# A change to a kernel

A Trainium2 kernel in Tile. Each change is traced through the code before it is run; then its result is given, and at the end why.

## The reference

~~~python
import jax, jax.numpy as jnp
from jax import lax
import numpy as np
D_MODEL = 1024
BATCH = 1
SEQ = 2048
DEPTH = 1
HEAD_A = 64
N_HEADS_A = 8
C_A = N_HEADS_A * HEAD_A
R_DECAY = 64
R_ICLR = 64
R_VRES = 32
GN_EPS = HEAD_A * 1e-5
C_B = 512
CONV_W = 3
C_C = 512
POOL_WINDOWS = (2, 4, 8, 16)
N_POOL_GROUPS = 4
G_C = C_C // N_POOL_GROUPS
N_BRANCH = 3
BRANCH_W = 512
NORM_EPS = 1e-6
N_RWKV_IN = 4 * C_A + R_DECAY + R_ICLR
N_CONV_IN = 4 * C_B
N_POOL_IN = 2 * C_C
N_GATE_IN = N_BRANCH * D_MODEL
N_IN = N_RWKV_IN + N_CONV_IN + N_POOL_IN + N_GATE_IN
kernel_name = 'hybrid_rwkv7_shortconv_pool_gated_parallel'
def rms_norm(x, g):
    xf = x.astype(jnp.float32)
    y = xf * lax.rsqrt(jnp.mean(xf * xf, axis=-1, keepdims=True) + NORM_EPS)
    return (y * g.astype(jnp.float32)).astype(x.dtype)
def token_shift(p, mu):
    p_prev = jnp.pad(p, ((0, 0), (1, 0), (0, 0)))[:, :-1]
    return p + (p_prev - p) * mu
def _rwkv7_step(state, inp):
    r_t, w_t, k_t, v_t, a_t, b_t = inp
    sa = jnp.einsum('bhvk,bhk->bhv', state, a_t)
    state = (state * w_t[:, :, None, :] + sa[..., None] * b_t[:, :, None, :]
             + v_t[..., None] * k_t[:, :, None, :])
    y_t = jnp.einsum('bhvk,bhk->bhv', state, r_t)
    return state, y_t
def rwkv7_branch(p_rwkv, w0, w_up, a0, a_up, k_k, k_a, r_k, gn_w, gn_b, v_first, vres):
    bsz, slen, _ = p_rwkv.shape
    dt = p_rwkv.dtype
    f32 = jnp.float32
    r, k, v, z, wd, ad = jnp.split(
        p_rwkv, [C_A, 2 * C_A, 3 * C_A, 4 * C_A, 4 * C_A + R_DECAY], axis=-1)
    w = -jax.nn.softplus(-(w0 + jnp.tanh(wd) @ w_up).astype(f32)) - 0.5
    v_layer = v
    if vres is not None:
        vd, v0, v_up = vres
        v = v + (v_first - v) * jax.nn.sigmoid(v0 + vd @ v_up)
    a = jax.nn.sigmoid(a0 + ad @ a_up)
    heads = lambda t: t.reshape(bsz, slen, N_HEADS_A, HEAD_A).astype(f32)
    kk = heads(k * k_k)
    kk = kk / jnp.maximum(jnp.sqrt(jnp.sum(kk * kk, axis=-1, keepdims=True)), 1e-12)
    k = k * (1 + (a - 1) * k_a)
    rh, kh, vh, ah = heads(r), heads(k), heads(v), heads(a)
    decay = heads(jnp.exp(-jnp.exp(w)))
    seq_major = lambda t: jnp.transpose(t, (1, 0, 2, 3))
    state0 = jnp.zeros((bsz, N_HEADS_A, HEAD_A, HEAD_A), f32)
    _, y = lax.scan(_rwkv7_step, state0,
                    (seq_major(rh), seq_major(decay), seq_major(kh), seq_major(vh),
                     seq_major(-kk), seq_major(kk * ah)))
    y = jnp.transpose(y, (1, 0, 2, 3))
    mean = jnp.mean(y, axis=-1, keepdims=True)
    var = jnp.mean(jnp.square(y - mean), axis=-1, keepdims=True)
    y = ((y - mean) * lax.rsqrt(var + GN_EPS)).reshape(bsz, slen, C_A)
    y = y * gn_w.astype(f32) + gn_b.astype(f32)
    bonus = jnp.sum(rh * kh * r_k.astype(f32), axis=-1, keepdims=True) * vh
    y = y + bonus.reshape(bsz, slen, C_A)
    out = y.astype(dt) * jax.nn.silu(z)
    return out, v_layer
def short_conv_branch(p_conv, conv_w):
    b, c, u, z = jnp.split(p_conv, 4, axis=-1)
    cu = c * u
    y = lax.conv_general_dilated(
        cu, conv_w[:, None, :], window_strides=(1,), padding=[(CONV_W - 1, 0)],
        dimension_numbers=('NWC', 'WIO', 'NWC'), feature_group_count=C_B)
    return b * y * jax.nn.silu(z)
def pool_branch(p_pool, pool_w, pool_scale):
    u, z = jnp.split(p_pool, 2, axis=-1)
    bsz, slen, _ = u.shape
    f32 = jnp.float32
    ug = u.reshape(bsz, slen, N_POOL_GROUPS, G_C).astype(f32)
    csum = jnp.cumsum(ug, axis=1)
    t = jnp.arange(1, slen + 1, dtype=f32)
    outs = []
    for gi, win in enumerate(POOL_WINDOWS):
        cg = csum[:, :, gi]
        prev = jnp.pad(cg, ((0, 0), (win, 0), (0, 0)))[:, :slen]
        cnt = jnp.minimum(t, float(win))[None, :, None]
        outs.append((cg - prev) / cnt - ug[:, :, gi])
    pooled = jnp.stack(outs, axis=2)
    mixed = jnp.einsum('bsgc,gcd->bsgd', pooled, pool_w.astype(f32)).reshape(bsz, slen, C_C)
    return (mixed * pool_scale.astype(f32)).astype(u.dtype) * jax.nn.silu(z)
def setup_inputs(seed: int = 0) -> dict:
    key = jax.random.key(seed)
    ks = iter(jax.random.split(key, 32))
    nrm = lambda shape, scale: scale * jax.random.normal(next(ks), shape, jnp.float32)
    uni = lambda shape, lo, hi: jax.random.uniform(next(ks), shape, jnp.float32, lo, hi)
    L = DEPTH
    Lv = DEPTH - 1
    return {
        'x': nrm((BATCH, SEQ, D_MODEL), 1.0),
        'pre_norm_w': 1.0 + nrm((L, D_MODEL), 0.1),
        'post_norm_w': 1.0 + nrm((L, D_MODEL), 0.1),
        'w_in': nrm((L, D_MODEL, N_IN), D_MODEL ** -0.5),
        'mu_shift': uni((L, N_RWKV_IN), 0.0, 1.0),
        'rwkv_w0': uni((L, C_A), -6.0, -1.0),
        'rwkv_w_up': nrm((L, R_DECAY, C_A), 0.1 * R_DECAY ** -0.5),
        'rwkv_a0': nrm((L, C_A), 0.1),
        'rwkv_a_up': nrm((L, R_ICLR, C_A), R_ICLR ** -0.5),
        'rwkv_k_k': 0.85 + nrm((L, C_A), 0.05),
        'rwkv_k_a': 1.0 + nrm((L, C_A), 0.05),
        'rwkv_r_k': nrm((L, N_HEADS_A, HEAD_A), 0.1),
        'rwkv_gn_w': 1.0 + nrm((L, C_A), 0.1),
        'rwkv_gn_b': nrm((L, C_A), 0.02),
        'vres_down': nrm((Lv, D_MODEL, R_VRES), D_MODEL ** -0.5),
        'vres_mu': uni((Lv, R_VRES), 0.0, 1.0),
        'vres_v0': nrm((Lv, C_A), 0.1),
        'vres_up': nrm((Lv, R_VRES, C_A), R_VRES ** -0.5),
        'conv_w': nrm((L, CONV_W, C_B), CONV_W ** -0.5),
        'pool_w': nrm((L, N_POOL_GROUPS, G_C, G_C), G_C ** -0.5),
        'pool_scale': 1.0 + nrm((L, C_C), 0.1),
        'w_branch': nrm((L, N_BRANCH, BRANCH_W, D_MODEL), BRANCH_W ** -0.5),
        'w_out': nrm((L, D_MODEL, D_MODEL), D_MODEL ** -0.5),
    }
def reference(x, pre_norm_w, post_norm_w, w_in, mu_shift, rwkv_w0, rwkv_w_up, rwkv_a0,
              rwkv_a_up, rwkv_k_k, rwkv_k_a, rwkv_r_k, rwkv_gn_w, rwkv_gn_b, vres_down,
              vres_mu, vres_v0, vres_up, conv_w, pool_w, pool_scale, w_branch, w_out):
    bsz, slen, _ = x.shape
    v_first = None
    for l in range(DEPTH):
        h = rms_norm(x, pre_norm_w[l])
        if l == 0:
            w_cat = w_in[l]
        else:
            w_cat = jnp.concatenate([w_in[l], vres_down[l - 1]], axis=1)
        p = h @ w_cat
        p_rwkv, p_conv, p_pool, p_gate = jnp.split(
            p[..., :N_IN],
            [N_RWKV_IN, N_RWKV_IN + N_CONV_IN, N_RWKV_IN + N_CONV_IN + N_POOL_IN], axis=-1)
        p_rwkv = token_shift(p_rwkv, mu_shift[l])
        if l == 0:
            vres = None
        else:
            vres = (token_shift(p[..., N_IN:], vres_mu[l - 1]), vres_v0[l - 1], vres_up[l - 1])
        y_a, v_layer = rwkv7_branch(p_rwkv, rwkv_w0[l], rwkv_w_up[l], rwkv_a0[l], rwkv_a_up[l],
                                    rwkv_k_k[l], rwkv_k_a[l], rwkv_r_k[l], rwkv_gn_w[l],
                                    rwkv_gn_b[l], v_first, vres)
        if l == 0:
            v_first = v_layer
        y_b = short_conv_branch(p_conv, conv_w[l])
        y_c = pool_branch(p_pool, pool_w[l], pool_scale[l])
        ys = jnp.stack([y_a, y_b, y_c], axis=0)
        proj = jnp.einsum('nbsc,ncd->nbsd', ys, w_branch[l])
        gates = jax.nn.sigmoid(p_gate.reshape(bsz, slen, N_BRANCH, D_MODEL))
        merged = jnp.einsum('bsnd,nbsd->bsd', gates, proj)
        out = merged @ w_out[l]
        x = x + rms_norm(out, post_norm_w[l])
    return x
_drawn_inputs = setup_inputs
def setup_inputs(seed=0):
    import zlib
    import numpy as np
    out = dict(_drawn_inputs(seed))
    spreads = {}
    factors = {'rwkv_w_up': 33.002, 'rwkv_a0': 4.165, 'rwkv_k_k': 8.262, 'rwkv_gn_b': 7.843}
    for name, (base, spread) in spreads.items():
        noise = np.random.default_rng([zlib.crc32(name.encode()), seed]).standard_normal(out[name].shape)
        drawn = base * np.exp(spread * noise) if base else spread * noise
        out[name] = __import__('jax').numpy.asarray(drawn.astype(out[name].dtype))
    for name, factor in factors.items():
        out[name] = (out[name] * factor).astype(out[name].dtype)
    return out
~~~

## The kernel

This version passes the check below. Parts that the changes do not touch are left out, as marked.

~~~python
import math
from contextlib import ExitStack
import concourse.bass as bass
import concourse.tile as tile
from concourse import mybir
from concourse.masks import make_identity
from concourse._compat import with_exitstack
F32 = mybir.dt.float32
F32R = mybir.dt.float32r
BF16 = mybir.dt.bfloat16
AF = mybir.ActivationFunctionType
ALU = mybir.AluOpType
AX = mybir.AxisListType
PSUM = bass.MemoryType.PSUM
P = 128
D = 1024
T = 2048
TH = 1024
BLK = 512
HK = 4
OPS = ("B11", "B21", "T2", "T1", "T3", "B22", "T4")
NB = TH // BLK
KT = D // P
C_A = 512
NCT = 4
N_RWKV = 4 * C_A + 128
# ... lines 27 to 45 left out
def trunk_kernel(ctx, tc, x, pre_norm_w, post_norm_w, w_in, mu_shift, rwkv_w0, rwkv_w_up,
                 rwkv_a0, rwkv_a_up, rwkv_k_k, rwkv_k_a, rwkv_r_k, rwkv_gn_w, rwkv_gn_b,
                 conv_w, pool_w, pool_scale, w_branch, w_out, out):
    nc = tc.nc
    pe, act, dve, pool, sp = nc.tensor, nc.scalar, nc.vector, nc.gpsimd, nc.sync
# ... lines 51 to 54 left out
    w_out = w_out[0]
    pool_w = pool_w[0]
    cst = ctx.enter_context(tc.tile_pool(name="cst", bufs=1))
    hp_ = ctx.enter_context(tc.tile_pool(name="hT", bufs=7))
    wp = ctx.enter_context(tc.tile_pool(name="wp", bufs=3))
    wk = ctx.enter_context(tc.tile_pool(name="wk", bufs=6))
    xp = ctx.enter_context(tc.tile_pool(name="xp", bufs=3))
    rp = ctx.enter_context(tc.tile_pool(name="rp", bufs=1))
    ps = ctx.enter_context(tc.tile_pool(name="ps", bufs=4, space=PSUM))
    rD = tc.dram_tile([P, NCT, T], F32, name="rD")
# ... lines 65 to 71 stand in the diff
    mD = tc.dram_tile([P, KT, T], F32, name="mD")
    hD = {o: tc.dram_tile([P, HK, BLK], F32, name=f"hD{o}") for o in OPS}
    wD = {o: tc.dram_tile([P, HK, BLK], F32, name=f"wD{o}") for o in OPS if o[0] == "T"}
    hR = {(0, 0): hD["B11"], (1, 0): hD["B21"], (1, 1): hD["B22"],
          (0, 1): tc.dram_tile([P, HK, BLK], F32, name="hDB12")}
    def mm_bank():
        return ps.tile([P, BLK], F32, tag="mm", name="mm")
    def rk_bank():
        return ps.tile([P, BLK], F32, tag="rk", name="rk")
    def work(name):
        return wk.tile([P, BLK + 16], F32, tag="wk", name=name)
    def bc(ap, axis, n):
        u = ap.unsqueeze(axis)
# ... lines 85 to 90 stand in the diff
        last_x[0] = sp.dma_start(xt, xT[j * P:(j + 1) * P, :]).ins
        return xt
    ident = cst.tile([P, P], F32, name="ident")
    make_identity(nc, ident)
    mhalf = cst.tile([P, 8], F32, name="mhalf")
    pool.memset(mhalf, -0.5)
    x0 = [load_x(0, 0), load_x(4, 1)]
    prow = rp.tile([KT, P], F32, tag="sb", name="prow")
    sp.dma_start(prow, pre_norm_w[0].rearrange("(n p) -> n p", p=P))
    x0 += [load_x(1, 2), load_x(5, 3)]
    pvec = cst.tile([P, KT], F32, name="pvec")
    vec = cst.tile([P, V_N], F32, name="vec")
    def vcol(c):
        return vec[:, c:c + 1]
    def wsplit(src):
        hi = wp.tile([P, HK, P], F32R, tag="wh", name="wh")
        act.copy(hi, src)
        lo = wp.tile([P, HK, P], F32R, tag="wl", name="wl")
        pool.tensor_tensor(lo, src, hi.bitcast(F32), ALU.subtract)
        return hi, lo
    def raw_piece(src):
        w = wp.tile([P, HK, P], F32, tag="ws", name="ws", bufs=5)
        sp.dma_start(w, src)
        return w
    def w_block(w, q, c):
        return w[q * BLK:(q + 1) * BLK, c:c + P].rearrange("(k p) n -> p k n", p=P)
    def load_w(w, c):
        return [wsplit(raw_piece(w_block(w, q, c))) for q in range(w.shape[0] // BLK)]
    def in_pair(ops, c1, c2, sink):
        return pair(ops, [w_block(w_in, q, c) for c in (c1, c2) for q in range(2)], sink)
    def product(bank, wt, op, start, stop=True):
        (hi, lo), (th, tl) = wt, op
        for k in range(HK):
# ... lines 124 to 130 stand in the diff
        product(ba, wsplit(a11), ops["B11"], True)
        p1 = work("p1")
        act.copy(p1[:, 16:], ba)
        sums[0].tensor_tensor(a11, a11, a21, ALU.subtract)
        yield
# ... lines 136 to 153 stand in the diff
        act.copy(u3[:, 16:], ba)
        dve.tensor_tensor(u3[:, 16:], u3[:, 16:], p5[:, 16:], ALU.add)
        sink(1, 1, u3[:, 16:], u3)
        yield
        product(bb, wsplit(a12), ops["B22"], False)
        dve.tensor_tensor(u2[:, 16:], u2[:, 16:], bb, ALU.add)
        sink(0, 1, u2[:, 16:], u2)
        yield
        product(ba, wsplit(a22), ops["T4"], False)
        sink(1, 0, ba, None)
        yield
    def single(ops, c):
        a1, a2 = load_w(w_in, c)
        ba, bb = mm_bank(), mm_bank()
        product(ba, a1, ops["B11"], True)
        p1 = work("p1")
        act.copy(p1[:, 16:], ba)
        yield
        product(bb, a1, ops["T1"], True, False)
        yield
        product(bb, a2, ops["B22"], False)
        dve.tensor_tensor(p1[:, 16:], p1[:, 16:], bb, ALU.add)
        yield
        product(ba, a2, ops["B21"], False)
        yield
        return [ba, p1[:, 16:]]
    def project(pieces, rhs_hi, rhs_lo, blocks):
        banks = [mm_bank() for _ in blocks]
        nk = 4 * len(pieces)
        for k in range(nk):
            hi, lo = pieces[k // 4]
            hi, lo = hi[:, k % 4, :], lo[:, k % 4, :]
            first, last = k == 0, k == nk - 1
            for bank, b in zip(banks, blocks):
                pe.matmul(bank, hi, rhs_hi(b, k), start=first, stop=False)
            for bank, b in zip(banks, blocks):
                pe.matmul(bank, hi, rhs_lo(b, k), start=False, stop=False)
            for bank, b in zip(banks, blocks):
                pe.matmul(bank, lo, rhs_hi(b, k), start=False, stop=last)
# ... lines 193 to 195 left out
    def new_op(o):
        hi = hp_.tile([P, HK, BLK], F32R, tag="hh", name=f"h{o}")
        lo = hp_.tile([P, HK, BLK], F32R, tag="hl", name=f"l{o}")
        return [hi[:, k, :] for k in range(HK)], [lo[:, k, :] for k in range(HK)]
    def spare_op(o):
        hi = rp.tile([P, HK, BLK], F32R, tag="XA", name=f"h{o}")
        lo = [rp.tile([P, 2, BLK], F32R, tag=t, name=f"l{o}") for t in ("BK", "GB")]
        return [hi[:, k, :] for k in range(HK)], [lo[k // 2][:, k % 2, :] for k in range(HK)]
    def fill_op(op, k, t, eng):
        act.copy(op[0][k], t)
        eng.tensor_tensor(op[1][k], t, op[0][k].bitcast(F32), ALU.subtract)
    def normalise(xs):
        ss = xp.tile([P, 4], F32, tag="ss", name="ss")
        for q, xt in enumerate(xs):
            act.activation(rk_bank(), xt, AF.Square, accum_out=ss[:, q:q + 1])
        rstd(ss)
        for xt in xs:
            dve.tensor_scalar(xt, xt, ss[:, 3:4], None, ALU.mult)
    def transposed(xt, q, o):
        bank = rk_bank()
        for k in range(HK):
            pe.transpose(bank[:, k * P:(k + 1) * P], xt[:, k * P:(k + 1) * P], ident)
        dve.tensor_tensor(o.rearrange("p (k t) -> p k t", k=HK), bank.rearrange("p (k t) -> p k t", k=HK),
                          bc(pvec[:, q * HK:(q + 1) * HK], 2, P), ALU.mult)
    LO = [pool if c == "p" else dve for c in "pdpdppddddd"]
    def first_ops(x0):
        ops = {o: (hp_.tile([P, HK, BLK], F32R, tag="hh", name=f"h{o}"),
                   hp_.tile([P, HK, BLK], F32R, tag="hl", name=f"l{o}")) for o in OPS}
        xs = dict(zip((0, 4, 1, 5), x0))
        pps = rk_bank()
        pe.transpose(pps[:, :KT], prow, ident[0:KT, 0:KT])
# ... lines 227 to 235 left out
        for j in range(4):
# ... lines 237 to 245 left out
            def put(o, t, eng):
                hi, lo = ops[o]
# ... lines 248 to 254 left out
            LO[7].tensor_tensor(t1, B[0, 1], B[0, 0], ALU.subtract)
            put("B21", B[1, 0], LO[1])
            LO[8].tensor_tensor(t3, B[1, 1], B[0, 1], ALU.subtract)
            LO[9].tensor_tensor(t2, t3, B[0, 0], ALU.add)
            put("T2", t2, LO[2])
            put("T1", t1, LO[3])
            put("T3", t3, LO[4])
            LO[10].tensor_tensor(t4, B[1, 0], t2, ALU.subtract)
            put("B22", B[1, 1], LO[5])
            put("T4", t4, LO[6])
        return {o: ([h[:, k, :] for k in range(HK)], [l[:, k, :] for k in range(HK)]) for o, (h, l) in ops.items()}
    def stage_ops(half):
        for j in range(TH // P):
            t0 = half * TH + j * P
            b, c0 = divmod(j, BLK // P)
            xs = []
            for q in range(2):
                xt = work("xt")[:, :BLK]
                sp.dma_start(xt, xT[t0:t0 + P, q * BLK:(q + 1) * BLK])
# ... lines 274 to 277 left out
            for q in range(2):
                t = work("hB")[:, :BLK]
                transposed(xs[q], q, t)
                sp.dma_start(hR[q, b][:, :, c0 * P:(c0 + 1) * P], t.rearrange("p (k t) -> p k t", k=HK))
            yield
        yield from stage_sums(lambda q, b, k, cs: hR[q, b][:, k, cs], hD)
    def stage_sums(block, dst):
        for k in range(2 * HK):
            k, cs = k // 2, slice(k % 2 * 256, k % 2 * 256 + 256)
            B = {}
            for q in range(2):
                t = work("hB")
                for b in range(2):
                    B[q, b] = t[:, b * 256:(b + 1) * 256]
                    sp.dma_start(B[q, b], block(q, b, k, cs))
            yield
            for o, out_, a, b in (("T1", B[0, 0], B[0, 1], B[0, 0]), ("T3", B[0, 1], B[1, 1], B[0, 1]),
                                  ("T2", B[1, 1], B[1, 1], B[0, 0]), ("T4", B[1, 0], B[1, 0], B[1, 1])):
                dve.tensor_tensor(out_, a, b, ALU.subtract)
                sp.dma_start(dst[o][:, k, cs], out_)
# ... lines 298 to 311 left out
    def prefetch_op(o, ks):
        for k in ks:
            t = early[o, k] = work("hB")[:, :BLK]
            sp.dma_start(t, hD[o][:, k, :])
    def load_op(o):
        op = new_op(o)
        for k in range(HK):
# ... lines 319 to 322 left out
    def rstd(ss):
        pool.tensor_tensor(ss[:, 2:3], ss[:, 0:1], ss[:, 1:2], ALU.add)
        pool.tensor_scalar(ss[:, 2:3], ss[:, 2:3], 1.0 / D, NORM_EPS, ALU.mult, ALU.add)
        pool.tensor_tensor(ss[:, 3:4], ss[:, 2:3], mhalf[:, 0:1], ALU.pow)
    def rwkv_cols(half, c, b, val):
        t0 = half * TH + b * BLK
        pm = work("pm")
        dve.tensor_copy(pm[:, 0:1], shc[:, c:c + 1])
        act.activation(pm[:, 1:BLK + 1], val, AF.Copy, scale=vcol(V_MU + c))
        dve.tensor_copy(shc[:, c:c + 1], pm[:, BLK:BLK + 1])
        sh = pm[:, 0:BLK]
        dve.scalar_tensor_tensor(sh, val, omu[:, c:c + 1], sh, ALU.mult, ALU.add)
# ... lines 335 to 342 stand in the diff
    def rwkv_pair(half, h, c):
        later = []
        def sink(e, b, val, _):
            if (e, b) == (1, 1):
                later.append(val)
                return
            rwkv_cols(half, c + e, b, val)
            if e == 1:
# ... lines 351 to 360 stand in the diff
        return flat(t).rearrange("p (i t) -> p i t", i=NCT)
    def ct(t):
# ... lines 363 to 410 stand in the diff
        act.activation(EG[:, :, 1:65], ct(S), AF.Exp, scale=-0.5 * DECAY)
        act.activation(ct(EN), ct(S), AF.Exp, scale=0.5 * DECAY)
# ... lines 413 to 419 stand in the diff
            dve.tensor_scalar(it(f)[:, i], it(ta)[:, i], hka[:, i:i + 1], hkb[:, i:i + 1], ALU.mult, ALU.add)
        dve.tensor_tensor(flat(f), flat(f), flat(k), ALU.mult)
        BK = rp.tile([P, 2 * NCT, P], F32, tag="BK", name="BK")
        for h in range(2):
            hs = half_of(h)
            dve.tensor_tensor(BK[hs, :, half_of(1 - h)], ct(f)[hs], ct(EN)[hs], ALU.mult)
        dve.scalar_tensor_tensor(flat(ta), flat(ta), 1.0, flat(kk), ALU.add, ALU.mult)
        for h in range(2):
            hs = half_of(h)
            dve.scalar_tensor_tensor(BK[hs, :, hs], ct(ta)[hs], 0.5, ct(EN)[hs], ALU.mult, ALU.mult)
# ... lines 430 to 438 stand in the diff
        GB = rp.tile([P, NCT, 2, P], F32, tag="GB", name="GB")
        for c in range(2):
            for h in range(2):
                hs, os_ = half_of(h), half_of(1 - h)
                bg = rk_bank()
                for i in range(NCT):
# ... lines 445 to 467 stand in the diff
        dve.tensor_tensor(flat(v), bb, flat(v), ALU.mult)
        ndf = nd.rearrange("q a s t -> (q a) s t")
        NBt = rp.tile([P, 16, 16], F32, tag="BK", name="NB")
        for u in range(2):
            us = slice(u * 16, u * 16 + 16)
            for g2 in range(2):
                sp.dma_start(NBt[(2 * u + g2) * 32:(2 * u + g2) * 32 + 32], ndf[:, us, us])
        for q in range(4):
            sp.dma_start(LT[q * 32:q * 32 + 16, :, 16:32], nd[q][:, 0:16, 16:32].rearrange("a s t -> s a t"))
        Tt = rp.tile([P, 8, 16], F32, tag="sa", name="Tt")
        tmp = rp.tile([P, 8, 16], F32, tag="sb", name="Ttmp")
        act.copy(Tt, tinit)
        for j in range(15):
            n = 15 - j
            dve.tensor_tensor(tmp[:, :, :n], bc(NBt[:, j, j + 1:], 1, 8), bc(Tt[:, :, j], 2, n), ALU.mult)
            dve.tensor_tensor(Tt[:, :, j + 1:], Tt[:, :, j + 1:], tmp[:, :, :n], ALU.add)
        tdf = td.rearrange("q a s t -> (q a) s t")
        for u in range(2):
            for g2 in range(2):
                c0 = u * 16 + g2 * 8
                sp.dma_start(tdf[:, c0:c0 + 8, u * 16:u * 16 + 16], Tt[(2 * u + g2) * 32:(2 * u + g2) * 32 + 32])
        quads = [(slice(q * 32, q * 32 + 32), slice(q % 2 * 32, q % 2 * 32 + 32)) for q in range(4)]
        for q, (qs, bs_) in enumerate(quads):
            sp.dma_start(TT[qs, :, bs_], td[q].rearrange("a s t -> s a t"))
        yield 8
        Td = rp.tile([P, 2 * NCT, 64], F32, tag="BK", name="Td")
        dve.transpose(Td.rearrange("p a t -> p (a t)"), TT.rearrange("p a t -> p (a t)"))
        bx = rk_bank()
        bxv = bx[:, :256].rearrange("p (a t) -> p a t", a=8)
        byv = bx[:, 256:].rearrange("p (a t) -> p a t", a=8)
        for q, (qs, bs_) in enumerate(quads):
            for a in range(2 * NCT):
                pe.matmul(bxv[qs, a], LT[qs, a], Td[qs, a, bs_], start=True, stop=True, tile_position=(q * 32, q * 32))
        X = rp.tile([P, 2 * NCT, 32], F32, tag="sb", name="X")
        act.copy(X, bxv)
        yield 1
        for q, (qs, bs_) in enumerate(quads):
            for a in range(2 * NCT):
                pe.matmul(byv[qs, a], X[qs, a], TT[qs, a, bs_], start=True, stop=True, tile_position=(q * 32, q * 32))
        for q, (qs, bs_) in enumerate(quads):
            o = TT[q * 32:q * 32 + 16, :, q % 2 * 32 + 16:q % 2 * 32 + 32]
            i_ = byv[q * 32:q * 32 + 16, :, 16:32]
            if q % 2:
                act.copy(o, i_)
            else:
                dve.tensor_copy(o, i_)
        T1 = rp.tile([P, 2 * NCT, 32], F32, tag="sc", name="T1")
        for h in range(2):
            s0 = slice(h * 64, h * 64 + 32)
            dve.transpose(T1[s0].rearrange("p a t -> p (a t)"), TT[s0, :, 0:32])
        yield 1
        b1 = rk_bank()
        b1v = b1[:, :256].rearrange("p (a t) -> p a t", a=8)
        b2v = b1[:, 256:].rearrange("p (a t) -> p a t", a=8)
        M1 = rp.tile([P, 2 * NCT, 32], F32, tag="sb", name="M1")
# ... lines 523 to 529 stand in the diff
        for h, (s0, s1) in enumerate(lowr):
            for a in range(2 * NCT):
# ... lines 532 to 563 stand in the diff
            tS = rp.tile([P, NCT, 64], F32, tag="sc", name="tS")
            for h in range(2):
                hs = half_of(h)
                dve.tensor_tensor(tS[hs], s3[hs], SV[hs, h], ALU.add)
                dve.tensor_tensor(SN[hs, h], tS[hs], bc(ec[hs, :, c], 2, 64), ALU.mult)
# ... lines 569 to 583 stand in the diff
        pool.tensor_tensor(m[:, 2], m[:, 1], mhalf, ALU.pow)
        dve.tensor_tensor(ct(d), ct(d), bc(m[:, 2], 2, 64), ALU.mult)
        y, z = el("y"), el("z")
# ... lines 587 to 599 stand in the diff
        dve.tensor_tensor(flat(y), flat(y), flat(v), ALU.add)
        pool.tensor_tensor(flat(y), flat(y), flat(z), ALU.mult)
        sp.dma_start(yD[0][:, :, t0:t0 + P], it(y))
        yield 1
    def silu2(val):
        t = work("silu")[:, :BLK]
        act.activation(t, val, AF.Tanh, scale=0.5)
        dve.scalar_tensor_tensor(t, t, 1.0, val, ALU.add, ALU.mult)
        return t
    def conv_tile(half, h, i):
# ... lines 610 to 612 left out
        def conv(e, b, val, _):
            got[e, b] = val
            for b in range(NB):
# ... lines 616 to 618 left out
                cu = work("cu")
                dve.tensor_copy(cu[:, 0:2], cvc[:, i, :])
                dve.tensor_tensor(cu[:, 2:BLK + 2], c, u, ALU.mult)
                dve.tensor_copy(cvc[:, i, :], cu[:, BLK:BLK + 2])
                act.activation(c, cu[:, 2:BLK + 2], AF.Copy, scale=qcv[:, 8 + i:9 + i])
                dve.scalar_tensor_tensor(c, cu[:, 1:BLK + 1], qcv[:, 4 + i:5 + i], c, ALU.mult, ALU.add)
                dve.scalar_tensor_tensor(c, cu[:, 0:BLK], qcv[:, i:i + 1], c, ALU.mult, ALU.add)
# ... lines 626 to 628 left out
        def gated(e, b, val, _):
            dve.tensor_tensor(ys[b], ys[b], silu2(val) if e else val, ALU.mult)
            done.append(b)
            if done.count(b) == 2:
                t0 = half * TH + b * BLK
                sp.dma_start(yD[1][:, i, t0:t0 + BLK], ys[b])
        yield from in_pair(h, col(0), col(3), gated)
    def pool_tile(half, h, i):
        w = WINDOWS[i]
        def sink(e, b, val, u):
            t0 = half * TH + b * BLK
            if e:
                sp.dma_start(yD[2][:, i, t0:t0 + BLK], silu2(val))
# ... lines 642 to 644 left out
            bufs = [work("win0"), work("win1")]
            step, cur, n = 1, u, 0
            while step < w:
                o = bufs[n % 2]
                x0 = 2 * step - 1
                dve.tensor_tensor(o[:, x0:], cur[:, x0:], cur[:, x0 - step:BLK + 16 - step], ALU.add)
# ... lines 651 to 653 left out
            pl = bufs[n % 2]
            o = 0
            if half == 0 and b == 0:
                cnt = xp.tile([P, 16], F32, tag="cnt", name="cnt", bufs=1)
# ... lines 658 to 660 left out
                dve.tensor_tensor(pl[:, 0:16], cur[:, 16:32], cnt, ALU.mult)
                dve.tensor_tensor(pl[:, 0:16], pl[:, 0:16], u[:, 16:32], ALU.subtract)
                o = 16
            dve.scalar_tensor_tensor(pl[:, o:BLK], cur[:, 16 + o:], 1.0 / w, u[:, 16 + o:], ALU.mult, ALU.subtract)
            sp.dma_start(pD[:, i, t0:t0 + BLK], pl[:, :BLK])
        yield from in_pair(h, OFF_POOL + i * P, OFF_POOL + 512 + i * P, sink)
    def mix_pooled(half):
        for i in range(NCT):
            pw = work("pw")[:, :P]
            sp.dma_start(pw, pool_w[i])
            pwh = wp.tile([P, P], F32R, tag="pwh", name="pwh", bufs=1)
            act.copy(pwh, pw)
            pwl = wp.tile([P, P], F32R, tag="pwl", name="pwl", bufs=1)
            pool.tensor_tensor(pwl, pw, pwh.bitcast(F32), ALU.subtract)
            for b in range(NB):
                t0 = half * TH + b * BLK
                pl = work("pl")[:, :BLK]
                sp.dma_start(pl, pD[:, i, t0:t0 + BLK])
                yield
                ph = wk.tile([P, BLK + 16], F32R, tag="wk", name="ph")[:, :BLK]
# ... lines 681 to 693 left out
    def gate_pair(half, h, n, d):
        def sink(e, b, val, tile_):
            t = work("gate")[:, :BLK] if tile_ is None else val
            act.activation(t, val, AF.Tanh, scale=0.5)
            t0 = half * TH + b * BLK
            sp.dma_start(gD[n][d + e, :, t0:t0 + BLK], t)
        yield from in_pair(h, OFF_GATE + n * D + d * P, OFF_GATE + n * D + (d + 1) * P, sink)
    def load_y(half, n, b):
        op = spare_op("y") if half and (n, b) == (1, 1) else new_op(f"y{n}")
        for i in range(NCT):
            t0 = half * TH + b * BLK
# ... lines 705 to 710 left out
    def merge_tile(half, ys, d):
        acc = [None] * NB
        for n in (1, 2, 0):
            y = [ys[n, b] for b in range(NB)]
            gs = []
            for b in range(NB):
                t0 = half * TH + b * BLK
# ... lines 718 to 728 left out
        for b in range(NB):
            t0 = half * TH + b * BLK
# ... lines 731 to 744 left out
    def out_pair(ops, post, j):
        xs, vals = {}, {}
        ss = [xp.tile([P, 4], F32, tag="ss", name="so") for _ in range(2)]
        for e in range(2):
            for b in range(2):
                xs[e, b] = more("xr")
                sp.dma_start(xs[e, b], xT[(j + e) * P:(j + e + 1) * P, b * BLK:(b + 1) * BLK])
        def sink(e, b, val, _):
            vals[e, b] = val
            act.activation(rk_bank(), val, AF.Square, accum_out=ss[e][:, b:b + 1])
# ... lines 755 to 757 left out
            for b in range(2):
                es = slice(b * BLK, (b + 1) * BLK)
                val = vals[e, b]
                o = val if (e, b) != (1, 0) else work("o")[:, :BLK]
                dve.scalar_tensor_tensor(o, val, ss[e][:, 3:4], post[:, es], ALU.mult, ALU.mult)
                dve.tensor_tensor(xs[e, b], xs[e, b], o, ALU.add)
                sp.dma_start(outT[(j + e) * P:(j + e + 1) * P, es], xs[e, b])
        def m_block(q, e):
            return mD[:, q * HK:(q + 1) * HK, (j + e) * P:(j + e + 1) * P]
        yield from pair(ops, [m_block(q, e) for e in range(2) for q in range(2)], sink)
    class Side:
# ... lines 769 to 778 left out
        def finish(self):
            for _ in self.gen:
                pass
            self.done = True
    def groups(gs):
        for g in gs:
            for n in rwkv_group(g):
                for _ in range(n):
                    yield
    def run(gen, *sides):
        for _ in gen:
# ... lines 790 to 801 left out
    vrow = rp.tile([P, P], F32, tag="sa", name="vrow")
    pool.memset(vrow, 0.0)
    for col, n, src in ((V_MU, 17, mu_shift[0]), (V_W0, 4, rwkv_w0[0]),
# ... lines 805 to 808 left out
        sp.dma_start(vrow[col:col + n, :], src.rearrange("(n p) -> n p", p=P))
    vps = rk_bank()
    pe.transpose(vps[:, :P], vrow, ident)
    dve.tensor_copy(vec, vps[:, :V_N])
    dvec = cst.tile([P, 61], F32, name="dvec")
    used = [0]
    def derived(c, n, s1, s2):
        t = dvec[:, used[0]:used[0] + n]
        used[0] += n
        dve.tensor_scalar(t, vec[:, c:c + n], s1, s2, ALU.mult, ALU.add)
        return t
    omu = derived(V_MU, 17, -1.0, 1.0)
    hw0 = derived(V_W0, 4, 0.5, 0.0)
    ha0 = derived(V_A0, 4, 0.5, 0.0)
    hka = derived(V_KA, 4, 0.5, 0.0)
    hkb = derived(V_KA, 4, -0.5, 1.0)
    qgw = derived(V_GNW, 4, 0.25, 0.0)
    qgb = derived(V_GNB, 4, 0.25, 0.0)
    qcv = derived(V_CONV, 12, 0.25, 0.0)
    qps = derived(V_PS, 4, 0.25, 0.0)
    qrk = derived(V_RK, 4, 0.25, 0.0)
    blockones = cst.tile([P, P], F32, name="blockones")
# ... lines 831 to 843 stand in the diff
    smask = cst.tile([P, BLK], BF16, name="smask")
    pool.memset(smask, 1.0)
    pool.memset(smask.rearrange("p (c t) -> p c t", t=64)[:, :, 0:1], 0.0)
    tinit = cst.tile([P, 8, 16], BF16, name="tinit")
    pool.memset(tinit, 0.0)
    for q in range(4):
        sl = tinit[q * 32:q * 32 + 32]
        pool.affine_select(out=sl, in_=sl, pattern=[[-1, 8], [1, 16]], compare_op=ALU.not_equal,
                           fill=1.0, base=-8 * (q % 2), channel_multiplier=0)
    LT = cst.tile([P, 2 * NCT, 32], F32, name="LT")
    pool.memset(LT, 0.0)
    shc = cst.tile([P, 17], F32, name="shc")
    pool.memset(shc, 0.0)
    cvc = cst.tile([P, NCT, 2], F32, name="cvc")
    pool.memset(cvc, 0.0)
    plc = cst.tile([P, NCT, 16], F32, name="plc")
    pool.memset(plc, 0.0)
    stk = [[cst.tile([P, 2, NCT, 64], F32, name=f"stk{c}{k}") for k in range(2)] for c in range(2)]
    pool.memset(stk[0][0], 0.0)
    TT = cst.tile([P, 2 * NCT, 64], F32, name="TT")
    pool.memset(TT, 0.0)
    td = tc.dram_tile([4, 2 * NCT, 32, 32], F32, name="td")
    sp.dma_start(td.rearrange("q a s t -> (q a s t)").rearrange("(p f) -> p f", p=P), LT.rearrange("p a t -> p (a t)"))
# ... lines 867 to 869 left out
    for half in range(2):
# ... lines 871 to 886 left out
            stage.finish()
            h = Lazy(OPS, load_op, 1)
            first_proj(1, h, side, mix)
            side.finish()
        mix.finish()
        stage.finish()
    for half in range(2):
        ys = Lazy([(n, b) for n in (1, 2, 0) for b in range(NB)], lambda o: load_y(half, *o), 2)
        for d in range(KT):
            run(merge_tile(half, ys, d), side)
# ... lines 897 to 903 stand in the diff
        run(out_pair(wo, post, j))
_INS = ["x", "pre_norm_w", "post_norm_w", "w_in", "mu_shift", "rwkv_w0", "rwkv_w_up", "rwkv_a0", "rwkv_a_up",
        "rwkv_k_k", "rwkv_k_a", "rwkv_r_k", "rwkv_gn_w", "rwkv_gn_b", "conv_w", "pool_w", "pool_scale",
        "w_branch", "w_out"]
def kernel(**inputs):
    import numpy as _np
    import concourse.bacc as _bacc
    from concourse.bass_utils import run_bass_kernel_spmd as _run
    nc = _bacc.Bacc("TRN2", target_bir_lowering=False, num_devices=1)
    arrays, args = {}, []
    for name in _INS:
        a = _np.ascontiguousarray(inputs[name])
        arrays[f"in_{name}"] = a
        args.append(nc.dram_tensor(f"in_{name}", a.shape, mybir.dt.from_np(a.dtype), kind="ExternalInput").ap())
    args.append(nc.dram_tensor("out", (1, T, D), F32, kind="ExternalOutput").ap())
# ... lines 919 to 922 left out
~~~

## The check

Each version is built for the chip and then run in the instruction-level simulator with its race detector on. The run must end, and the outputs must be finite and agree with the reference within bounds. A version can fail by a data race, a semaphore race, a deadlock, NaN or inf, wrong values, a read of memory that it has not written, or a refusal by the build. The simulator fills memory that was never written with NaN and refuses most reads of bytes that still belong to an earlier tile. Tile gives a tile its slot at its first write; tiles of one tag take their slots in the order in which the code first writes them, while other ready work may be reordered; a deadlock over slots is found when the kernel is built.

## Change 1, to the kernel above

~~~diff
--- before.py
+++ after.py
@@ -65,7 +65,7 @@
     kD = tc.dram_tile([P, NCT, T], F32, name="kD")
     vD = tc.dram_tile([P, NCT, T], F32, name="vD")
     zD = tc.dram_tile([P, NCT, T], F32, name="zD")
-    twD = tc.dram_tile([P, T], F32, name="twD")
+    loraD = [tc.dram_tile([P, NCT, T], F32, name=f"lora{n}D") for n in range(2)]
     yD = [tc.dram_tile([P, NCT, T], F32, name=f"yD{n}") for n in range(3)]
     pD = tc.dram_tile([P, NCT, T], F32, name="pD")
     gD = [tc.dram_tile([KT, P, T], F32, name=f"gD{n}") for n in range(3)]
@@ -85,6 +85,8 @@
         shape = list(u.shape)
         shape[axis] = n
         return u.to_broadcast(shape)
+    def half_of(h):
+        return slice(h * 64, h * 64 + 64)
     last_x, last_lo = [None], [None]
     def load_x(j, n):
         xt = rp.tile([P, D], F32, tag=("XA", "BK", "GB", "BKs")[n % 4], name="xt")
@@ -124,7 +126,7 @@
             pe.matmul(bank, hi[:, k, :], th[k], start=start and k == 0, stop=False, skip_group_check=True)
             pe.matmul(bank, hi[:, k, :], tl[k], start=False, stop=False, skip_group_check=True)
             pe.matmul(bank, lo[:, k, :], th[k], start=False, stop=stop and k == HK - 1, skip_group_check=True)
-    sums = [pool]
+    sums = [pool, pool, pool, pool]
     def pair(ops, blocks, sink):
         a11, a21, a22, a12 = [raw_piece(blocks[n]) for n in (0, 2, 3, 1)]
         ba, bb = mm_bank(), mm_bank()
@@ -136,18 +138,18 @@
         product(bb, wsplit(a12), ops["B21"], True)
         dve.tensor_tensor(p1[:, 16:], p1[:, 16:], bb, ALU.add)
         s = wp.tile([P, HK, P], F32, tag="s", name="s", bufs=1)
-        sums[0].tensor_tensor(s, a22, a11, ALU.subtract)
+        sums[1].tensor_tensor(s, a22, a11, ALU.subtract)
         sink(0, 0, p1[:, 16:], p1)
         yield
         product(ba, wsplit(s), ops["T2"], False)
         u2 = work("u2")
         act.copy(u2[:, 16:], ba)
-        sums[0].tensor_tensor(a21, a21, a22, ALU.add)
+        sums[2].tensor_tensor(a21, a21, a22, ALU.add)
         yield
         product(bb, wsplit(a21), ops["T1"], True)
         p5 = work("p5")
         act.copy(p5[:, 16:], bb)
-        sums[0].tensor_tensor(a12, a12, s, ALU.subtract)
+        sums[3].tensor_tensor(a12, a12, s, ALU.subtract)
         yield
         product(ba, wsplit(a11), ops["T3"], False)
         u3 = work("u3")
@@ -335,8 +337,7 @@
         kind, i = divmod(c, NCT)
         if kind == 4:
             act.activation(sh[0:64], sh[0:64], AF.Tanh)
-            sp.dma_start(twD[:, t0:t0 + BLK], sh)
-            return
+            return sh
         if kind == 3:
             sh = silu2(sh)
         sp.dma_start((rD, kD, vD, zD)[kind][:, i, t0:t0 + BLK], sh)
@@ -351,10 +352,28 @@
                 rwkv_cols(half, c + 1, 1, later[0])
         yield from in_pair(h, c * P, (c + 1) * P, sink)
     def rwkv_single(half, h, c):
+        up = wp.tile([P, HK, P], F32, tag="ws", name="up", bufs=5)
+        for n, w in enumerate((rwkv_w_up, rwkv_a_up)):
+            sp.dma_start(up[half_of(n)], w[0].rearrange("k (i n) -> k i n", i=NCT))
+        uh, ul = wsplit(up)
         for b, val in enumerate((yield from single(h, c * P))):
-            rwkv_cols(half, c, b, val)
+            t0 = half * TH + b * BLK
+            sh = rwkv_cols(half, c, b, val)
+            th, tl = [wk.tile([P, BLK + 16], F32R, tag="wk", name="tw")[:, :BLK] for _ in range(2)]
+            act.copy(th, sh)
+            dve.tensor_tensor(tl, sh, th.bitcast(F32), ALU.subtract)
+            for n, bias in enumerate((hw0, ha0)):
+                ns = half_of(n)
+                for i in range(NCT):
+                    bank = mm_bank()
+                    pe.matmul(bank, uh[ns, i, :], th[ns], start=True, stop=False)
+                    pe.matmul(bank, uh[ns, i, :], tl[ns], start=False, stop=False)
+                    pe.matmul(bank, ul[ns, i, :], th[ns], start=False, stop=True)
+                    o = work("lo")[:, :BLK]
+                    act.activation(o, bank, AF.Tanh, bias=bias[:, i:i + 1], scale=0.5)
+                    sp.dma_start(loraD[n][:, i, t0:t0 + BLK], o)
     def el(name):
-        return rp.tile([P, 8, 65], F32, tag="e", name=name, bufs=9)
+        return rp.tile([P, 8, 65], F32, tag="e", name=name, bufs=10)
     def flat(t):
         return t.rearrange("p a b -> p (a b)")[:, :BLK]
     def it(t):
@@ -363,48 +382,33 @@
         return flat(t).rearrange("p (a t) -> p a t", t=64)
     def c4(ap):
         return ap.rearrange("p (i c) t -> p i c t", c=2)
-    def half_of(h):
-        return slice(h * 64, h * 64 + 64)
     def rwkv_group(g):
         t0 = g * P
-        r, k, v = el("r"), el("k"), el("v")
-        tw = rp.tile([P, P], F32, tag="twd", name="twd")
-        sp.dma_start(tw, twD[:, t0:t0 + P])
-        for t, d in ((k, kD), (v, vD), (r, rD)):
+        r, k, v, sw, ta = el("r"), el("k"), el("v"), el("sw"), el("ta")
+        for t, d in ((k, kD), (sw, loraD[0]), (ta, loraD[1]), (v, vD), (r, rD)):
             sp.dma_start(it(t), d[:, :, t0:t0 + P])
         yield 1
-        bw, ba = rk_bank(), rk_bank()
-        for i in range(NCT):
-            pe.matmul(bw[:, i * P:(i + 1) * P], lora[0:64, i * P:(i + 1) * P], tw[0:64, :], start=True, stop=True)
-        for i in range(NCT):
-            pe.matmul(ba[:, i * P:(i + 1) * P], lora[64:128, i * P:(i + 1) * P], tw[64:128, :], start=True, stop=True)
-        sw, ta = el("sw"), el("ta")
         kk, sq = el("kk"), el("sq")
         dve.tensor_tensor(it(kk), it(k), bc(vec[:, V_KK:V_KK + 4], 2, P), ALU.mult)
         act.activation(flat(sq), flat(kk), AF.Square)
-        for i in range(NCT):
-            act.activation(it(sw)[:, i], bw[:, i * P:(i + 1) * P], AF.Tanh, bias=hw0[:, i:i + 1], scale=0.5)
-        for i in range(NCT):
-            act.activation(it(ta)[:, i], ba[:, i * P:(i + 1) * P], AF.Tanh, bias=ha0[:, i:i + 1], scale=0.5)
         yield 1
         bs = rk_bank()
-        for a in range(2 * NCT):
-            for h in range(2):
-                hs = half_of(h)
-                pe.matmul(bs[hs, a:a + 1], ct(sq)[hs, a], blockones[hs, h * 64:h * 64 + 1], start=True, stop=True)
+        for i in range(NCT):
+            pe.matmul(bs[:, 2 * i:2 * i + 2], it(sq)[:, i], blockones[:, 0:P:64], start=True, stop=True)
         bv = rk_bank()
-        bv4 = bv.rearrange("p (c i v) -> p c i v", c=2, i=NCT)
-        for c in range(2):
-            for i in range(NCT):
-                for h in range(2):
-                    pe.matmul(bv4[half_of(1 - h), c, i], c4(ct(v))[half_of(h), i, c], ident[half_of(h), half_of(h)],
-                              start=True, stop=True)
+        for i in range(NCT):
+            pe.transpose(bv[:, i * P:(i + 1) * P], it(v)[:, i], ident)
+        bvv = bv.rearrange("p (i h v) -> p h i v", i=NCT, h=2)
         dve.tensor_scalar(flat(sw), flat(sw), 1.0, None, ALU.add)
         S = el("S")
         dve.tensor_tensor_scan(flat(S), smask, flat(sw), 0.0, ALU.mult, ALU.add)
         m = rp.tile([P, 3, 8], F32, tag="gst", name="gst")
         rs = m[:, 2]
-        dve.tensor_scalar(rs, bs[:, :8], 1e-24, None, ALU.max)
+        rc = rs.rearrange("p (i c) -> p i c", c=2)
+        bsv = bs[:, :8].rearrange("p (i h) -> p i h", h=2)
+        for c in range(2):
+            for h in range(2):
+                dve.tensor_scalar(rc[half_of(h), :, c], bsv[half_of(c), :, h], 1e-24, None, ALU.max)
         dve.reciprocal(rs, rs)
         EG, EN = el("EG"), el("EN")
         pool.memset(EG[:, :, 0:1], 1.0)
@@ -413,7 +417,7 @@
         for c in range(2):
             for h in range(2):
                 for kind in range(2):
-                    act.copy(stk[c][kind][half_of(1 - h), h], bv4[half_of(1 - h), c])
+                    act.copy(stk[c][kind][half_of(1 - h), h], bvv[half_of(c), h])
         yield 1
         f = el("f")
         for i in range(NCT):
@@ -430,9 +434,9 @@
         XA = rp.tile([P, 2, NCT, 2, P], F32, tag="XA", name="XA")
         for h in range(2):
             hs = half_of(h)
-            dve.scalar_tensor_tensor(XA[hs, h, :, :, 0:64], c4(ct(kk))[hs], -1.0, c4(EG[:, :, 0:64])[hs],
-                                     ALU.mult, ALU.mult)
-            dve.tensor_tensor(XA[hs, h, :, :, 64:128], c4(ct(r))[hs], c4(EG[:, :, 1:65])[hs], ALU.mult)
+            x4 = XA[hs, h].rearrange("p i c t -> p i (c t)").rearrange("p i (b t) -> p i b t", t=64)
+            dve.scalar_tensor_tensor(x4[:, :, 1:3], c4(ct(kk))[hs], -1.0, c4(EG[:, :, 0:64])[hs], ALU.mult, ALU.mult)
+            dve.tensor_tensor(x4[:, :, 0:4:3], c4(ct(r))[hs], c4(EG[:, :, 1:65])[hs], ALU.mult)
         for i in range(NCT):
             dve.scalar_tensor_tensor(it(r)[:, i], it(r)[:, i], qrk[:, i:i + 1], it(f)[:, i], ALU.mult, ALU.mult)
         yield 3
@@ -445,23 +449,23 @@
                     pe.matmul(bg[:, i * P:(i + 1) * P], BK[hs, 2 * i + c, :],
                               XA[hs, h, i, c, :], start=True, stop=True)
                 g3 = bg.rearrange("p (i t) -> p i t", i=NCT)
-                dve.tensor_tensor(GB[hs, :, c, :], g3[hs], bc(gmask[hs, :], 1, NCT), ALU.mult)
-                dve.tensor_tensor(XA[os_, h, :, c, :], g3[os_], bc(gmask[os_, :], 1, NCT), ALU.mult)
+                dve.tensor_tensor(GB[hs, :, c, :], g3[hs], bc(gmask[hs, c * 64:c * 64 + P], 1, NCT), ALU.mult)
+                dve.tensor_tensor(XA[os_, h, :, c, :], g3[os_], bc(gmask[os_, c * 64:c * 64 + P], 1, NCT), ALU.mult)
             yield 1
-        gn = GB.rearrange("p i c t -> p (i c) t")[:, :, 0:64]
-        dve.tensor_tensor(gn, gn, bc(rs, 2, 64), ALU.mult)
+        gn = GB.rearrange("p i c t -> p i (c t)")[:, :, 64:192].rearrange("p i (c t) -> p i c t", c=2)
+        dve.tensor_tensor(gn, gn, bc(rc, 3, 64), ALU.mult)
         nd = tc.dram_tile([4, 2 * NCT, 32, 32], F32, name=f"nd{g}")
         for q in range(4):
             b2 = q % 2
-            sp.dma_start(nd[q].rearrange("a s t -> s a t"),
-                         GB[q * 32:q * 32 + 32].rearrange("p i c t -> p (i c) t")[:, :, b2 * 32:b2 * 32 + 32])
+            for c in range(2):
+                sp.dma_start(nd[q].rearrange("(i c) s t -> s i c t", c=2)[:, :, c],
+                             gn[q * 32:q * 32 + 32, :, c, b2 * 32:b2 * 32 + 32])
         BKs = rp.tile([P, 2, 2 * NCT, 64], F32, tag="BKs", name="BKs")
-        for h in range(2):
+        for n in range(2):
             bt = rk_bank()
-            for a in range(2 * NCT):
-                pe.transpose(bt[:, a * 64:a * 64 + 64], BK[half_of(h), a, :],
-                             ident[half_of(h), half_of(h)])
-            act.copy(BKs[:, h].rearrange("p a k -> p (a k)"), bt)
+            for a in range(NCT):
+                pe.transpose(bt[:, a * P:a * P + P], BK[:, n * NCT + a, :], ident)
+            act.copy(BKs[:, :, n * NCT:(n + 1) * NCT], bt.rearrange("p (a h k) -> p h a k", a=NCT, h=2))
             yield 1
         bb = rk_bank()
         pe.matmul(bb, blockones, flat(r), start=True, stop=True)
@@ -523,7 +527,7 @@
         lowr = [(slice(h * 64, h * 64 + 32), slice(h * 64 + 32, h * 64 + 64)) for h in range(2)]
         for h, (s0, s1) in enumerate(lowr):
             for a in range(2 * NCT):
-                pe.matmul(b1v[s1, a], GB[s0, a // 2, a % 2, 32:64], T1[s0, a], start=True, stop=True,
+                pe.matmul(b1v[s1, a], gn[s0, a // 2, a % 2, 32:64], T1[s0, a], start=True, stop=True,
                           tile_position=(h * 64, h * 64 + 32))
             act.copy(M1[s1], b1v[s1])
         yield 1
@@ -532,32 +536,32 @@
                 pe.matmul(b2v[s0, a], M1[s1, a], TT[s1, a, 32:64], start=True, stop=True,
                           tile_position=(h * 64 + 32, h * 64))
             act.copy(TT[s0, :, 32:64], b2v[s0])
-        by = rk_bank()
-        by4 = by.rearrange("p (c i v) -> p c i v", c=2, i=NCT)
+        yt = el("yt")
+        y4 = flat(yt).rearrange("p (i h v) -> p h i v", i=NCT, h=2)
+        by = [rk_bank().rearrange("p (c i v) -> p c i v", c=2, i=NCT) for _ in range(2)]
         ec = c4(EG)[:, :, :, 64]
         for c in range(2):
             SV, UV = stk[c]
             SN = stk[1 - c][0]
-            br = rk_bank()
-            r3 = br[:, :256].rearrange("p (i v) -> p i v", i=NCT)
-            u3 = br[:, 256:].rearrange("p (i v) -> p i v", i=NCT)
+            bu = rk_bank()
+            u3 = bu[:, :256].rearrange("p (i v) -> p i v", i=NCT)
+            s3 = bu[:, 256:].rearrange("p (i v) -> p i v", i=NCT)
             for i in range(NCT):
                 for h in range(2):
-                    pe.matmul(r3[half_of(h), i], XA[:, h, i, c, 0:64], SV[:, h, i], start=True, stop=True)
+                    pe.matmul(by[h][:, c, i], XA[:, h, i, c, :], SV[:, h, i], start=True, stop=False,
+                              skip_group_check=True)
             R = rp.tile([P, NCT, 64], F32, tag="sa", name="R")
-            act.copy(R, r3)
+            for h in range(2):
+                act.copy(R[half_of(h)], by[h][half_of(1 - c), c])
             yield 1
             for i in range(NCT):
                 for h in range(2):
                     hs = half_of(h)
                     pe.matmul(u3[hs, i], TT[hs, 2 * i + c], R[hs, i], start=True, stop=True)
-            rc = rs.rearrange("p (i c) -> p i c", c=2)
             for h in range(2):
                 hs = half_of(h)
                 dve.tensor_tensor(UV[hs, h], u3[hs], bc(rc[hs, :, c], 2, 64), ALU.mult)
             yield 1
-            bS = rk_bank()
-            s3 = bS[:, :256].rearrange("p (i v) -> p i v", i=NCT)
             for i in range(NCT):
                 for h in range(2):
                     pe.matmul(s3[half_of(h), i], BKs[:, h, 2 * i + c], UV[:, h, i], start=True, stop=True)
@@ -569,15 +573,15 @@
             yield 1
             for i in range(NCT):
                 for h in range(2):
-                    pe.matmul(by4[half_of(h), c, i], XA[:, h, i, c, 64:128], SV[:, h, i], start=True, stop=False)
-                for h in range(2):
                     hs = half_of(h)
-                    pe.matmul(by4[hs, c, i], GB[hs, i, c, 64:128], UV[hs, h, i], start=False, stop=True)
-        by3 = by.rearrange("p (a v) -> p a v", a=8)
-        dve.tensor_reduce(m[:, 0], by3, AX.X, ALU.add)
+                    pe.matmul(by[h][half_of(c), c, i], GB[hs, i, c, c * 64:c * 64 + 64], UV[hs, h, i], start=False,
+                              stop=True, skip_group_check=True)
+            for h in range(2):
+                act.copy(y4[half_of(c), h], by[h][half_of(c), c])
+        dve.tensor_reduce(m[:, 0], ct(yt), AX.X, ALU.add)
         dve.tensor_scalar(m[:, 0], m[:, 0], -1.0 / 64, None, ALU.mult)
-        d, q = el("d"), el("q")
-        dve.tensor_tensor(ct(d), by3, bc(m[:, 0], 2, 64), ALU.add)
+        d, q = yt, el("q")
+        dve.tensor_tensor(ct(d), ct(d), bc(m[:, 0], 2, 64), ALU.add)
         act.activation(flat(q), flat(d), AF.Square)
         dve.tensor_reduce(m[:, 1], ct(q), AX.X, ALU.add)
         dve.tensor_scalar(m[:, 1], m[:, 1], 1.0 / 64, GN_EPS, ALU.mult, ALU.add)
@@ -587,13 +591,8 @@
         sp.dma_start(it(z), zD[:, :, t0:t0 + P])
         yield 4
         bt = rk_bank()
-        d4 = flat(d).rearrange("p (c i v) -> p c i v", c=2, i=NCT)
-        for c in range(2):
-            for i in range(NCT):
-                for h in range(2):
-                    hs = half_of(h)
-                    o = i * P + c * 64
-                    pe.matmul(bt[hs, o:o + 64], d4[hs, c, i], ident[hs, hs], start=True, stop=True)
+        for i in range(NCT):
+            pe.transpose(bt[:, i * P:(i + 1) * P], it(d)[:, i], ident)
         for i in range(NCT):
             act.activation(it(y)[:, i], bt[:, i * P:(i + 1) * P], AF.Identity,
                            bias=qgb[:, i:i + 1], scale=qgw[:, i:i + 1])
@@ -831,13 +830,10 @@
     pool.memset(blockones, 0.0)
     pool.memset(blockones[0:64, 0:64], 1.0)
     pool.memset(blockones[64:128, 64:128], 1.0)
-    lora = cst.tile([P, C_A], F32, name="lora")
-    sp.dma_start(lora[0:64, :], rwkv_w_up[0])
-    sp.dma_start(lora[64:128, :], rwkv_a_up[0])
-    gmask = cst.tile([P, P], BF16, name="gmask")
+    gmask = cst.tile([P, 3 * 64], BF16, name="gmask")
     pool.memset(gmask, 1.0)
     for h in range(2):
-        for part, base in ((0, -1), (1, 0)):
+        for part, base in ((0, 0), (1, -1), (2, 0)):
             sl = gmask[h * 64:h * 64 + 64, part * 64:part * 64 + 64]
             pool.affine_select(out=sl, in_=sl, pattern=[[1, 64]], compare_op=ALU.is_ge, fill=0.0,
                                base=base, channel_multiplier=-1)
@@ -897,7 +893,7 @@
         if half == 0:
             side.finish()
     wo = Lazy(OPS, load_wo, 1)
-    sums[0] = dve
+    sums[:] = [dve] * 4
     post = rp.tile([P, D], F32, tag="BKs", name="post")
     sp.dma_start(post, post_norm_w[0].partition_broadcast(P))
     for j in range(0, T // P, 2):
~~~

### Trace

1. Hunks in diff order:
 - `twD` becomes `loraD`, two [P, NCT, T] DRAM tiles. `half_of` moves up.
 - `sums` becomes a four-entry list; `pair` indexes 0..3, and the tail sets `sums[:] = [dve] * 4`.
 - `rwkv_cols` kind 4 returns `sh`. `rwkv_single` loads `up` (tag `ws`), splits it (`wh`/`wl`), and uses `mm` banks and `wk` tiles.
 - Tag `e` goes from 9 to 10 buffers; `twd` and `lora` disappear.
 - `rwkv_group`: `bs` and `bv` are formed time-major, with cross-half copies into `rc` and `stk`.
 - `XA` column blocks are reordered by chunk; `gmask` grows to 192 columns; `gn` and `nd` follow.
 - `BKs` is made by full 128x128 transposes.
 - Chunk loop: two `by` banks held across both chunks, `bu` shared by `u3` and `s3`, and a new `yt`.
 - The tail statistics and the final transposes use the time-major layout.

2. `loraD`. Each half of `up` is written by `sp.dma_start(up[half_of(n)], ...)`: a [64, 512] source seen as [64, 4, 128], so all 128 partitions are written before `wsplit(up)`. `uh[ns, i, :]` is [64, 128] against `th[ns]` [64, 512], giving one [128, 512] bank. The bias and 0.5 scale equal those of the removed activations. `th` and `tl` start on the same partitions as `uh[ns]`. `hw0` and `ha0` are assigned before the half loop calls this. Values match.

3. Can slots starve in `rwkv_single`? The `wh` tiles live are `uh`, `a1`, `a2`: exactly 3 of 3. `a1` and `a2` die with `single`, and nothing in `rwkv_single` asks for a fourth. `ba` is last read at b=0 before the first lora bank. In `wk`, `p1`, `pm`, `th`, `tl` are 4 of 6, and `pm` dies once `tl` exists; each `lo` dies at its DMA. Tiles held by `prefetch_op` depend on calls left out, so nothing further is claimed there.

4. Tag `e`. First writes run k, sw, ta, v, r, kk, sq, S, EG, EN: ten, all fitting. `f` reuses sq, sw or S, which end at the `bs` matmuls, the scan and the two exps. Later `yt` joins only v and EG as needed tiles. Space: +2080 B for the tenth `e` tile, +128 B for `gmask`, −2048 B for `lora`, −512 B for `twd`; the net is −352 B.

5. Norms. `pe.matmul(bs[:, 2 * i:2 * i + 2], it(sq)[:, i], blockones[:, 0:P:64])` gives [time 128, head 2]; columns 0 and 64 of `blockones` select the two halves. `rc[half_of(h), :, c]` takes `bsv[half_of(c), :, h]`, shape [64, 4] on both sides. For c=1, h=0 it reads PSUM partitions 64-127 and writes SBUF 0-63. Is that shift legal? The Trainium skill's Vector page models the input and output start quadrants separately, and here there is one PSUM input only. The four copies cover all of `rs` before `reciprocal`.

6. `bv` holds [time, (i h v)]. `stk[c][kind][half_of(1-h), h]` takes `bvv[half_of(c), h]`, [64, 4, 64], which is the value at time c*64+s, as before. Closed by the matching index.

7. Column order of `XA`. `x4` has blocks 0..3 = (c0 first, c0 second, c1 first, c1 second). The kk product goes to `1:3`, the r product to `0:4:3`, that is 0 and 3. So c=0 is [R|A] and c=1 is [A|R]. `gmask` is inclusive, strict, inclusive; its slice `c * 64:c * 64 + P` gives [inclusive, strict] for c=0 and [strict, inclusive] for c=1, which agrees. `gn` takes columns 64:192 of (c t): the two A blocks. `M1` uses `gn[s0, a // 2, a % 2, 32:64]`, the same bytes as the old A block. The `nd` DMAs carry [32, 4, 32] on both sides, with a = 2i+c. `GB[hs, i, c, c * 64:c * 64 + 64]` is the R block for both chunks.

8. `BKs`. A transpose of `BK[:, n * NCT + a, :]` gives 128 rows by (h k); the copy places [P, 2, 4, 64] into a-range n*4..n*4+3. This matches the old per-head transposes.

9. `by` layout. With c=0, output rows 0-63 are the R products and 64-127 the A products; with c=1 they are swapped. `act.copy(R[half_of(h)], by[h][half_of(1 - c), c])` therefore reads A, and y sits in `half_of(c)`. The layout closes. The `rk` banks needed are two `by` plus one `bu` per chunk, 4 at most. `u3` is read into `UV` before the `s3` matmuls start, and a start keeps data bytes, so sharing `bu` is harmless.

10. Do the accumulation groups in `by[h]` survive? Each bank is [P, 2, 4, 64] fp32, 2 KiB: one whole bank. The opening loop issues `pe.matmul(by[h][:, c, i], XA[:, h, i, c, :], SV[:, h, i], start=True, stop=False, skip_group_check=True)` for i = 0, 1, 2, 3. With c=0, h=0 the columns are 0-63, 64-127, 128-191, 192-255, on all four quadrants.

 The Trainium skill's PSUM page says that a first matmul clears the written bits of the entire 2 KiB bank on the quadrants it writes, keeping the data, and that a later matmul without the flag overwrites where the bit is clear.
 - i=0: bits set on 0-63.
 - i=1: bank cleared, bits set on 64-127 only.
 - i=2: bits on 128-191 only.
 - i=3: bits on 192-255 only.

 The data of all four are still present, so the reads into `R` are right.

11. Closing the same groups, after `R`, `UV`, the state update and a yield: `pe.matmul(by[h][half_of(c), c, i], GB[...], UV[hs, h, i], start=False, stop=True, skip_group_check=True)`.
 - i=0, c=0: columns 0-63 on quadrants 0 and 1 have clear bits, so the product overwrites the R part instead of adding to it.
 - i=1 and i=2: the same.
 - i=3: bits set, so it adds correctly.

 At c=1 the columns 256-511 repeat it: the start at columns 448-511 is last, and only i=3 accumulates. `by[0]` and `by[1]` are separate banks, so neither shields the other.

 Does anything set the bits between? The only TensorE writes in between go to `bu`, another live tile and hence another bank. ScalarE reads of `by` do not change bits.

12. Was this order present before? The removed code opened a group for each h at one i and immediately closed both before the next i; the two h outputs lay in different quadrants. No second start came between a group's start and its finish. The new split opens four groups and closes them later, while `skip_group_check=True` is set on both matmuls.

13. Size of the error: for i = 0, 1, 2 (six of eight heads) `y4` receives only the B-path term. The state contribution and the masked K·V contribution, carried by the first matmul, are lost. Group normalisation follows, so the result is a differently shaped, finite y at full scale, far from the reference. `tensor_reduce`, `d` and the transposes stay finite through the `GN_EPS` term.

14. Remaining places. `act.copy(y4[half_of(c), h], ...)` fills both partition halves of `yt` over c before the reductions. `m[:, 2]` is overwritten only after the last use of `rc`. `it(d)[:, i]` is [time, (h v)], transposed back to channels correctly. `sums[:] = [dve] * 4` is an in-place update seen by `pair`.

15. Weighing: layout, masks, slots and space close on the printed lines. The bank-wide clearing in `by[h]` is certain on every schedule, since TensorE runs these matmuls in program order, and it raises no error by itself. The forecast is finite but wrong values from the first group of tokens on.

Verdict before the run: it gives wrong values (chance of passing: 10 in 100).

### Result

The version gave wrong values.

~~~text
output 0 (1, 2048, 1024): relative error 5.191e-01 (under 2e-2 is asked for); farthest at (0, 1149, 81): 2.3252389430999756 for -2.5589845180511475
~~~

## Trying a fix

Steps 10 to 13 found this fault. The message gives only relative error 5.191e-01 and the value 2.3252389430999756 for -2.5589845180511475 at (0, 1149, 81): finite, as `start=True` at every `i` clears the whole `by[h]` bank. Each bank needs one clear, at its first matmul.

~~~diff
--- before.py
+++ after.py
@@ -549,5 +549,5 @@
             for i in range(NCT):
                 for h in range(2):
-                    pe.matmul(by[h][:, c, i], XA[:, h, i, c, :], SV[:, h, i], start=True, stop=False,
+                    pe.matmul(by[h][:, c, i], XA[:, h, i, c, :], SV[:, h, i], start=c == i == 0, stop=False,
                               skip_group_check=True)
             R = rp.tile([P, NCT, 64], F32, tag="sa", name="R")
~~~

The matmul at c=0, i=0 spans all 128 partitions, so it clears every written bit of its bank. The other seven openings cover disjoint columns, find clear bits and overwrite; all eight closings then find set bits and add. The risk is that the openings now rely on TensorE queue order within a bank, and that an error of 0.519 may have hidden a layout fault. No tile or byte is added, and the traced layouts close, which outweighs this. Chance of passing: 90 in 100.

The patched version passed the check.

The run confirms that one clear per bank lets the closing products add; the patched version was not run on a chip. The patch cures the fault and gives up nothing: both `by` banks, the shared `bu` and the split between opening and closing stay, and no tile or wait is added. The same pass accepts the traced layouts as built together, not each hunk alone. No other printed place opens several groups in a bank before closing them.

## Why change 1 failed

The deciding rule is on the Trainium skill's PSUM page: a first matmul clears the written bits of its whole bank on the quadrants it writes and keeps the data. Before the change, the second start in a bank always fell in the other two quadrants or after the first group had closed.

A chip would be harmed: the page reports this overwrite as measured on trn2, with no error raised.

The trace in hindsight. The forecast was right. Steps 10 and 11 decided it, by following the written bits through the four starts and the closers; the run of the patched version, which differs in that flag alone, confirms them.

Step 12 is false as worded: "No second start came between a group's start and its finish". In the removed code the h=1 start fell between the h=0 start and its finish. It cleared only the other two quadrants, which is what protected the h=0 sum. Step 11 is too narrow in "The only TensorE writes in between go to `bu`": the yields between opening and closing let other generators issue matmuls, such as the projections into `mm` banks. Those also go to other live tiles and hence other banks, so its conclusion stands.

Recounted and correct: −352 B, four `rk` banks, six of eight heads, columns 448-511 last.

Step 5 closed the partition shift on a timing model, not on a legality rule. The patched version keeps those lines, so the check accepts them. Step 3 left `prefetch_op` open because its calls are left out; the pass settles that for the check too. No run showed a second fault.

To carry over. When a change opens a PSUM accumulation group in a bank where another group is still open, follow the written bits per bank and quadrant through every start flag, and look hardest where `skip_group_check=True` is set.
